# A change to a kernel

A Trainium2 kernel in raw Bass. Each change is traced through the code before it is run; then its result is given, and at the end why.

## The inputs

From the reference program:

~~~python
D_MODEL = 1024
BATCH = 1
SEQ = 512
DEPTH = 2
CHUNK = 64
N_MIXERS = 2
HEAD_DIM_GDN = 128
N_HEADS_GDN = D_MODEL // HEAD_DIM_GDN
GDN_DIM = N_HEADS_GDN * HEAD_DIM_GDN
CONV_K = 4
HEAD_DIM_FOX = 64
N_HEADS_FOX = D_MODEL // HEAD_DIM_FOX
FOX_DIM = N_HEADS_FOX * HEAD_DIM_FOX
Q_BLOCK = 128
N_GROUPS = 4
EXPERTS_PER_GROUP = 8
TOP_K = 2
D_EXPERT = D_MODEL // 4
EPS = 1e-6
kernel_name = 'hybrid_gdn_fox_hmoe_adaln'
_drawn_inputs = setup_inputs
def setup_inputs(seed: int = 0) -> dict:
    key = jax.random.key(seed)
    ks = jax.random.split(key, 24)
    nrm = lambda k, shape, s: jax.random.normal(k, shape, jnp.float32) * s
    n_a = (DEPTH + 1) // N_MIXERS
    n_b = DEPTH // N_MIXERS
    gdn_in = 4 * GDN_DIM + 2 * N_HEADS_GDN
    fox_in = 4 * FOX_DIM + N_HEADS_FOX
    dt = jnp.exp(jax.random.uniform(ks[7], (n_a, N_HEADS_GDN), jnp.float32,
                                    minval=math.log(1e-3), maxval=math.log(1e-1)))
    return {
        'x': nrm(ks[0], (BATCH, SEQ, D_MODEL), 1.0),
        'c': nrm(ks[1], (BATCH, D_MODEL), 1.0),
        'ada_w': nrm(ks[2], (DEPTH, D_MODEL, 6 * D_MODEL), 0.5 * D_MODEL ** -0.5),
        'ada_b': nrm(ks[3], (DEPTH, 6 * D_MODEL), 0.02),
        'gdn_w_in': nrm(ks[4], (n_a, D_MODEL, gdn_in), D_MODEL ** -0.5),
        'gdn_conv': nrm(ks[5], (n_a, CONV_K, 3 * GDN_DIM), CONV_K ** -0.5),
        'gdn_a_log': jnp.log(jax.random.uniform(ks[6], (n_a, N_HEADS_GDN), jnp.float32, minval=1.0, maxval=16.0)),
        'gdn_dt_bias': dt + jnp.log(-jnp.expm1(-dt)),
        'gdn_norm': 1.0 + nrm(ks[8], (n_a, HEAD_DIM_GDN), 0.02),
        'gdn_w_out': nrm(ks[9], (n_a, GDN_DIM, D_MODEL), GDN_DIM ** -0.5),
        'fox_w_in': nrm(ks[10], (n_b, D_MODEL, fox_in), D_MODEL ** -0.5),
        'fox_b_f': 3.0 + nrm(ks[11], (n_b, N_HEADS_FOX), 0.5),
        'fox_q_norm': 1.0 + nrm(ks[12], (n_b, HEAD_DIM_FOX), 0.02),
        'fox_k_norm': 1.0 + nrm(ks[13], (n_b, HEAD_DIM_FOX), 0.02),
        'fox_w_out': nrm(ks[14], (n_b, FOX_DIM, D_MODEL), FOX_DIM ** -0.5),
        'moe_w_group': nrm(ks[15], (DEPTH, D_MODEL, N_GROUPS), D_MODEL ** -0.5),
        'moe_b_group': nrm(ks[16], (DEPTH, N_GROUPS), 0.01),
        'moe_w_router': nrm(ks[17], (DEPTH, D_MODEL, N_GROUPS * EXPERTS_PER_GROUP), D_MODEL ** -0.5),
        'moe_b_router': nrm(ks[18], (DEPTH, N_GROUPS * EXPERTS_PER_GROUP), 0.01),
        'moe_w_gate_up': nrm(ks[19], (DEPTH, N_GROUPS, EXPERTS_PER_GROUP, D_MODEL, 2 * D_EXPERT), D_MODEL ** -0.5),
        'moe_w_down': nrm(ks[20], (DEPTH, N_GROUPS, EXPERTS_PER_GROUP, D_EXPERT, D_MODEL), D_EXPERT ** -0.5),
        'final_norm': 1.0 + nrm(ks[21], (D_MODEL,), 0.02),
    }
def setup_inputs(seed=0):
    import zlib
    import numpy as np
    out = dict(_drawn_inputs(seed))
    spreads = {}
    factors = {'gdn_norm': 6.449,
     'fox_b_f': 21.624,
     'fox_q_norm': 33.433,
     'fox_k_norm': 30.823,
     'moe_b_group': 30.096,
     'moe_b_router': 26.563,
     'final_norm': 7.515}
    for name, (base, spread) in spreads.items():
        noise = np.random.default_rng([zlib.crc32(name.encode()), seed]).standard_normal(out[name].shape)
        drawn = base * np.exp(spread * noise) if base else spread * noise
        out[name] = __import__('jax').numpy.asarray(drawn.astype(out[name].dtype))
    for name, factor in factors.items():
        out[name] = (out[name] * factor).astype(out[name].dtype)
    return out
~~~

## The kernel

This version passes the check below. Parts that the changes do not touch are left out, as marked.

~~~python
from contextlib import ExitStack
import numpy as np
import concourse.bass as bass
from concourse import mybir
F32 = mybir.dt.float32
F32R = mybir.dt.float32r
I32 = mybir.dt.int32
ALU = mybir.AluOpType
ACT = mybir.ActivationFunctionType
AX_X = mybir.AxisListType.X
P = 128
T, D = 512, 1024
NT, KD = T // P, D // P
H = 8
# ... lines 15 to 17 left out
CONV = 4
LEVELS = 7
EPS = 1e-6
ADA_W = 256
ADA_FIRST = 8
ADA_PER_HEAD = 5
# ... lines 24 to 33 left out
class Link:
    def __init__(self, eng, sem, passed=None):
        self.eng, self.sem, self.base, self.k, self.passed = eng, sem, 0, 0, passed
    def __call__(self, ins):
        self.k += 1
        ins.then_inc(self.sem, 1)
        self.eng.wait_ge(self.sem, self.base + self.k)
        if self.passed is not None and not isinstance(self.base, int):
            self.eng.sem_inc(self.passed, 1)
    def enter(self, i, per):
        self.start, self.per = self.base + self.k, per
        self.base, self.k = i * per + self.start, 0
    def leave(self, n):
        assert self.k == self.per, f"links per iteration: {self.k}"
        self.base, self.k = self.start + n * self.per, 0
def after(eng, sem, n):
    if not isinstance(n, int) or n > 0:
        eng.wait_ge(sem, n)
def build(nc, x, c, ada_w, ada_b, gdn_w_in, gdn_conv, gdn_a_log, gdn_dt_bias, gdn_norm, gdn_w_out,
# ... lines 53 to 55 left out
    with ctx:
# ... lines 57 to 62 left out
        def sem(name):
            return ctx.enter_context(nc.semaphore(name))
# ... lines 65 to 71 left out
        X = sb("X", [P, NT, D])
# ... lines 73 to 80 left out
        Dr = sb("Dr", [P, 2, 2048])
# ... lines 82 to 87 left out
        before = sb("before", [P, P])
# ... lines 89 to 92 left out
        cact = sb("cact", [P, KD])
# ... lines 94 to 100 left out
        taps = sb("taps", [P, 3 * CONV])
# ... lines 102 to 105 left out
        bias_row = sb("bias_row", [P, 2, ADA_W])
        ada_acc = sb("ada_acc", [P, 2, ADA_W])
# ... lines 108 to 136 left out
        def first_item(a):
            flat = Wr[:, 1:4].rearrange("p s k n -> p (s k n)")
            v = flat[:, a * 2048:(a + 1) * 2048] if a < 6 else Dr[:, a - 6, :]
            return v.rearrange("p (k n) -> p k n", k=KD)
        cv = Carve(after_ot)
        cin = [cv(T + CONV - 1) for _ in range(2)]
# ... lines 143 to 153 left out
        S = cv(P)
# ... lines 155 to 160 left out
        vraw, eg, vS, sgate, on = cv(NT, P), cv(NT, P), cv(NT, P), cv(NT, P), cv(NT, P)
# ... lines 162 to 202 left out
        sidx = cv(3, 1, dt=I32)
        gidx_i = cv(4, 1, dt=I32)
        place2 = cv(2 * NT, P)
        Y = [arena[:, a:a + NT * D].rearrange("p (n d) -> p n d", n=NT) for a in (0, 8 * D)]
        PS = [ctx.enter_context(nc.psum_tensor(f"PS{i}", [P, 512], F32)) for i in range(8)]
        consts = sem("consts")
        small_in, small2_in = sem("small_in"), sem("small2_in")
        x_in = sem("x_in")
        cols_ps, cols_ok = sem("cols_ps"), sem("cols_ok")
        act_setup = sem("act_setup")
        dve_link, act_link, pool_link = sem("dve_link"), sem("act_link"), sem("pool_link")
        pool_passed, dve_passed = sem("pool_passed"), sem("dve_passed")
        ada_in = sems("ada_in", 2)
        ada_first = sems("ada_first", ADA_FIRST // 2)
        ada_sum2 = sem("ada_sum2")
        ada_ps, ada_rowok = sem("ada_ps"), sem("ada_rowok")
        ada_out = sems("ada_out", 2)
        bc_in = sem("bc_in")
        gate_in = sem("gate_in")
        mix_w = sems("mix_w", 2)
        moe_w = sems("moe_w", 4)
        moe_d = sems("moe_d", 2)
        n_rs, n_h, n_tr, n_ta, n_tb = sem("n_rs"), sem("n_h"), sem("n_tr"), sem("n_ta"), sem("n_tb")
        h_hi, h_lo = sem("h_hi"), sem("h_lo")
        w_hi, w_lo, w_lo_pool = sem("w_hi"), sem("w_lo"), sem("w_lo_pool")
        x_out, x_back = sem("x_out"), sem("x_back")
        proj_ps = sem("proj_ps")
        ev_pj = sem("ev_pj")
        conv_ok = sem("conv_ok")
# ... lines 232 to 242 left out
        wo_ps, wo_ok, y1_ok = sem("wo_ps"), sem("wo_ok"), sem("y1_ok")
# ... lines 244 to 265 left out
        def _(sp):
            def load(dst, src, s):
                sp.dma_start(dst, src).then_inc(s, 16)
            def ada_load(a, layer, col, free_sem, free_n):
                slot = a % 2
                after(sp, free_sem, free_n)
                load(Dr[:, slot, :].rearrange("p (k n) -> p k n", k=KD), ada_v[layer, :, :, ds(col, ADA_W)], ada_in[slot])
                load(bias_row[0:1, slot, :], ada_b[layer:layer + 1, ds(col, ADA_W)], ada_in[slot])
# ... lines 274 to 278 left out
            load(rows_in[0:CONV * 24, :], gdn_conv.rearrange("a j (m p) -> (a j m) p", p=P), small_in)
# ... lines 280 to 288 left out
            for a in range(ADA_FIRST):
# ... lines 290 to 300 left out
            sp.wait_ge(ada_ps, ADA_FIRST)
            section_loads(gdn_w_in, 1, 1, mix_w[1])
            def expert_load(i, e, slot):
                load(Wr[:, slot], moe_w_gate_up[i].rearrange("g e (k p) n -> (g e) p k n", p=P)[ds(e, 1)]
                     .rearrange("a p k n -> p (a k) n"), moe_w[slot])
            def down_load(i, e, slot):
                load(Dr[:, slot, :].rearrange("p (k n) -> p k n", k=2),
                     moe_w_down[i].rearrange("g e (k p) n -> (g e) p k n", p=P)[ds(e, 1)]
                     .rearrange("a p k n -> p (a k) n"), moe_d[slot])
            def ada_of_head(d, par, between):
                for q in range(ADA_PER_HEAD):
                    if q == 2:
                        between()
                    a = par + q
                    layer, col = (0, (d * 2 + 8 + q) * ADA_W) if q < 2 else (1, (d * 3 + (q - 2)) * ADA_W)
                    n = d * ADA_PER_HEAD + q - 1
                    if isinstance(n, int) and n <= 0:
                        ada_load(a, layer, col, ada_ps, ADA_FIRST)
                    else:
                        ada_load(a, layer, col, ada_sum2, n)
            def head_load(h, slot):
                sp.wait_ge(proj_ps, (h - 1) * 4)
                section_loads(gdn_w_in, h, slot, mix_w[slot])
            def out_load(w, nh, slot, s):
                load(Wr[:, slot], w[0].rearrange("(k p) n -> p k n", p=P)[:, :, nh * 512:nh * 512 + 512], s)
            def after_projection(layer):
                sp.wait_ge((proj_ps, fpj_ps)[layer], 4 * H)
                out_load((gdn_w_out, fox_w_out)[layer], 1, 1, mix_w[1])
                if layer == 0:
                    load(X[:], x.rearrange("a (n p) d -> p (a n) d", p=P), x_back)
                else:
                    sp.wait_ge(x_out, 16 * NT)
                    load(X[:], x_rows.rearrange("(n p) d -> p n d", p=P), x_back)
                for e in range(2):
                    expert_load(layer, e, e + 2)
# ... lines 336 to 339 left out
            with sp.Fori(0, 2) as j:
# ... lines 341 to 345 left out
            def sublayer_rows(layer):
                for s in range(2):
                    if layer == 0:
                        sp.wait_ge(ada_out[s], 8 * ADA_PER_HEAD * H)
                if layer == 1:
                    sp.wait_ge(wo_ok, WO)
                load(gateB[:], ada_rows[layer, 2 * D:3 * D].partition_broadcast(P), gate_in)
                sp.wait_ge(n_h, 4 * 2 * layer + 4)
                load(shiftB[:], ada_rows[layer, 3 * D:4 * D].partition_broadcast(P), bc_in)
                load(scaleB[:], ada_rows[layer, 4 * D:5 * D].partition_broadcast(P), bc_in)
            def experts(i):
                m = M
                B = i * NE
                if i == 0:
                    sp.wait_ge(ada_sum2, ADA_PER_HEAD * H)
                for e in range(2):
                    down_load(i, e, e)
                sp.wait_ge(wo_ps, i * 2 * NT + NT)
                expert_load(i, 2, 0)
                for n in range(NT):
                    sp.wait_ge(n_h, 4 * (2 * i + 1) + n + 1)
                    load(h_rows[i][n * P:n * P + P, :], hrow[n % 2], hr_out[n % 2])
                    if n == 1:
                        sp.wait_ge(wo_ps, (i + 1) * 2 * NT)
                        expert_load(i, 3, 1)
                sp.wait_ge(wo_ok, i * WO + 2 * NT)
                load(gateB[:], ada_rows[i, 5 * D:6 * D].partition_broadcast(P), gate_in)
                with sp.Fori(0, NE // 4 - 1) as j:
                    for u in range(4):
# ... lines 375 to 386 left out
                down_slot = Dr[:, 0, :].rearrange("p (k n) -> p k n", k=2)
# ... lines 388 to 401 left out
                with sp.If(n_x > 1):
                    with sp.Fori(1, n_x) as j:
# ... lines 404 to 426 left out
            for n in range(NT):
                sp.wait_ge(wo_ok, 2 * NT + n + 1)
                load(x_rows[n * P:n * P + P, :], X[:, n, :], x_out)
            with sp.Fori(0, 3) as j:
# ... lines 431 to 445 left out
        def _(pe):
# ... lines 447 to 472 left out
            for a in range(ADA_FIRST):
# ... lines 474 to 477 left out
                for k in range(KD):
                    mm(PS[2 + a % 2][:, 0:ADA_W], cact[:, k:k + 1].to_broadcast([P, P]), first_item(a)[:, k, :],
                       start=(k == 0), stop=False)
                mm(PS[2 + a % 2][:, 0:ADA_W], ones[0:1, :], bias_first[:, a * ADA_W:(a + 1) * ADA_W],
                   start=False, stop=True).then_inc(ada_ps, 1)
# ... lines 483 to 493 left out
            def project(s, slot, a, b):
                for f in range(a, b):
                    m, k = f // KD, f % KD
                    if f == 0:
                        if isinstance(s, int) and s < 2:
                            pe.wait_ge(w_lo_pool, KD * (s + 1))
                        else:
                            pe.wait_ge(w_lo, (s - 1) * KD)
                    if m == 0 and isinstance(s, int) and s == 0:
                        pe.wait_ge(h_lo, k + 1)
                    if k == 0:
                        n = s * 4 + (m - 1)
                        after(pe, ev_pj, n)
                    last = mm3(PS[m % 2][:], Whi[:, slot * KD + k, m * P:m * P + P], Wlo[:, slot * KD + k, m * P:m * P + P],
                               hHi[:, k, :], hLo[:, k, :], k)
                    if k == KD - 1:
                        last.then_inc(proj_ps, 1)
            project(0, 0, 0, KD)
            pe.wait_ge(decay_dve, 2)
            mm(PS[5][:, 0:32], upto[:], la, start=True, stop=True)
            mm(PS[5][:, 32:64], ones[:], la, start=True, stop=True).then_inc(decay_ps, 1)
            def ada_item(d, q, par):
                pe.wait_ge(ada_sum2, d * 5 + (q + 1))
                if q == 0:
                    pe.wait_ge(kd_ok, d + 1)
                else:
                    pe.wait_ge(ada_rowok, d * 5 + (ADA_FIRST + q))
                mm(PS[2][0:1, 0:ADA_W], ones[:, 0:1], ada_acc[:, (par + q) % 2, :], start=True, stop=True).then_inc(ada_ps, 1)
            def delta(d, fill, par):
                pe.wait_ge(row_ok, d + 1)
                after(pe, ada_rowok, d * 5 + ADA_FIRST)
                after(pe, ro_ok, d)
                for n in range(NT):
                    mm(tile(PS[2], n), lah[:, 0, n:n + 1].to_broadcast([P, P]), upto[:], start=True, stop=True)
                for n in range(NT):
                    last = mm(tile(PS[3], n), lah[:, 1, n:n + 1].to_broadcast([P, P]), ident[:], start=True, stop=True)
                last.then_inc(gb_ps, 1)
                fill(0, 5)
# ... lines 532 to 558 left out
                for l in range(1, LEVELS):
# ... lines 560 to 570 left out
                    if l in ADA_LEVELS:
                        ada_item(d, ADA_LEVELS.index(l), par)
# ... lines 573 to 587 left out
                for n in range(NT):
# ... lines 589 to 595 left out
                    if n == 2:
                        ada_item(d, 3, par)
# ... lines 598 to 611 left out
                ada_item(d, 4, par)
# ... lines 613 to 616 left out
            def out_part(layer, w_sem, ready, fills):
                def fill(a, b):
                    for f in range(2 * (KD - 1) * a // fills, 2 * (KD - 1) * b // fills):
                        u, k = f // (KD - 1), f % (KD - 1)
                        if f == 0:
                            pe.wait_ge(ready, H - 1)
                            pe.wait_ge(w_sem[0], (layer + 1) * MIX_W)
                            out_banks_free(layer)
                        mm(PS[u][:], tile(OT[:, k, :], u), Wr[:, 0, k, :], start=(k == 0), stop=False)
                return fill
            def out_banks_free(layer):
                pe.wait_ge(ev_pj if layer == 0 else fev, 4 * H)
            project(0, 0, KD, 4 * KD)
            def step(s, slot):
                delta(s - 1, lambda a, b: project(s, slot, a, b), 1 - slot)
            step(1, 1)
            with pe.Fori(0, 3) as j:
                step(j * 2 + 2, 0)
                step(j * 2 + 3, 1)
            delta(H - 1, out_part(0, mix_w, ot_ok, 4 * KD), 1)
            pe.wait_ge(ada_rowok, ADA_FIRST + ADA_PER_HEAD * H)
            def out_projection(layer, w_sem, ready, ready_n):
                pe.wait_ge(ready, ready_n)
                base = layer * WO
                for nh in range(2):
                    pe.wait_ge(w_sem[nh], (layer + 1) * MIX_W)
                    for n in range(NT):
# ... lines 644 to 649 left out
                        if u >= NT + 2:
                            norm_transposes(2 * layer + 1, u - NT - 2)
                for n in range(2):
                    narrow(2 * layer + 1, [n], routW[:, layer], NG + NE)
                    norm_transposes(2 * layer + 1, n + 2)
                narrow(2 * layer + 1, [2, 3], routW[:, layer], NG + NE).then_inc(r_ps, 1)
            def experts(i):
# ... lines 657 to 689 left out
                def down(e, u, w_n):
                    pe.wait_ge(m["at"], e + (B + 1))
                    pe.wait_ge(moe_d[u], w_n * 16 + 8 * B)
                    if not isinstance(e, int) or e > 0:
                        pe.wait_ge(m["ya"], e + B)
                        pe.wait_ge(m["yb"], e + B)
                    for nh in range(2):
                        for k in range(2):
                            last = mm(PS[6 + nh][:], acT[u][:, k, :],
                                      Dr[:, u, k * D + nh * 512:k * D + nh * 512 + 512], start=(k == 0), stop=(k == 1))
# ... lines 700 to 714 left out
                with pe.Fori(0, 6) as j:
# ... lines 716 to 728 left out
                with pe.If(n_x > 0):
                    with pe.Fori(0, n_x) as j:
# ... lines 731 to 744 left out
                        for nh in range(2):
                            for k in range(2):
                                last = mm(PS[6 + nh][:], acT[0][:, k, :],
                                          Dr[:, 0, k * D + nh * 512:k * D + nh * 512 + 512], start=(k == 0), stop=(k == 1))
# ... lines 749 to 767 left out
            def project_pair(p, slot, a, b):
                for f in range(a, b):
                    if f == 0:
                        pe.wait_ge(w_lo_pool, p * KD + 3 * KD)
                    if f < 16:
                        m, k = f // KD, f % KD
                        if m == 0 and isinstance(p, int) and p == 0:
# ... lines 775 to 844 left out
            with pe.Fori(0, 3) as j:
# ... lines 846 to 851 left out
        def _(act):
            A = nc.scalar.activation
# ... lines 854 to 859 left out
            def rsqrt(dst, src, scale, bias, tmp=None):
                tmp = dst if tmp is None else tmp
                link(A(tmp, src, ACT.Ln, bias=eps_ap[0:dst.shape[0]], scale=scale))
                return A(dst, tmp, ACT.Exp, bias=bias, scale=-0.5)
            def scaled_rows(phase, n):
                i = phase // 2 - 1
                act.wait_ge(y_in[n], 32 * (i + 1))
                nc.scalar.mul(Y[0][:, n, :], Y[0][:, n, :], w1[:, n:n + 1]).then_inc(y1_ok, 1)
            def weights_hi(slot, pieces):
                for k in pieces:
                    cp(Whi[:, slot * KD + k, :], Wr[:, slot, k, :]).then_inc(w_hi, 1)
            def h_parts(phase):
                act.wait_ge(n_h, 4 * phase + NT)
                if phase:
                    act.wait_ge(x_out, 16 * NT)
                act.wait_ge(n_tb, 4 * phase + NT)
                act.wait_ge(n_ta, 4 * phase + NT)
                for k in range(KD):
                    cp(hHi[:, k, :], hT[:, k, :]).then_inc(h_hi, 1)
            def rstd_tile(phase, n):
                link(A(sq_junk, X[:, n, :], ACT.Square, accum_out=ss[:, n:n + 1]))
                rsqrt(rstd[:, n:n + 1], ss[:, n:n + 1], 1.0 / D, 0.0, ss[:, n:n + 1]).then_inc(n_rs, 1)
            def norm(phase):
                for n in range(NT):
                    if phase in (2, 4):
                        if n == 0:
                            scaled_rows(phase, 0)
                        if n < NT - 1:
                            scaled_rows(phase, n + 1)
# ... lines 889 to 901 left out
            A(cact[:], cols[:, 96:104], ACT.Silu).then_inc(act_setup, 1)
# ... lines 903 to 905 left out
            for a in range(ADA_FIRST):
                act.wait_ge(ada_ps, a + 1)
                to, col = (shiftB, a * ADA_W) if a < 4 else (scaleB, (a - 4) * ADA_W)
                A(to[:, col:col + ADA_W], PS[2 + a % 2][:, 0:ADA_W], ACT.Identity,
# ... lines 910 to 927 left out
            def take_product(s, m):
# ... lines 929 to 933 left out
                cp(cin[m % 2][:, CONV - 1:], PS[m % 2][:]).then_inc(ev_pj, 1)
# ... lines 935 to 937 left out
            def delta(d, take, par, w_n=None):
                log_exp_tables()
                act.wait_ge(ss_ps, d * 2 + 1)
                rsqrt(sqk, PS[4][:], 1.0, 0.0).then_inc(rr_ok, 1)
                act.wait_ge(ss_ps, d * 2 + 2)
                rsqrt(sqq, PS[5][:], 1.0, eps_c[:, 2:3]).then_inc(rr_ok, 1)
                act.wait_ge(diff_ok, d + 1)
                A(egB, PS[2][:], ACT.Exp).then_inc(egb_ok, 1)
                act.wait_ge(msk_ok, d + 1)
                A(dT, dT, ACT.Exp).then_inc(dT_ok, 1)
                take(0)
                act.wait_ge(x1_ps, d + 1)
                cp(Xi, PS[5][:]).then_inc(x1_ok, 1)
                for l in range(1, LEVELS):
                    act.wait_ge(p_ps, d * 6 + l)
                    cp(Pp, PS[4][:]).then_inc(p_ok, 1)
                    if l == 4:
                        take(1)
                    if w_n is not None:
                        if l == 1:
                            act.wait_ge(mix_w[par], w_n * 64)
                        weights_hi(par, PIECES[l])
                    if l in ADA_LEVELS:
                        ada_item(d, ADA_LEVELS.index(l), par)
                act.wait_ge(wt_ps, d + 1)
                cp(nWT, PS[4][:]).then_inc(wt_ok, 1)
                for n in range(NT):
                    act.wait_ge(vn_ps, d * 4 + (n + 1))
                    cp(vnew[:, n % 2, :], PS[5][:, 0:P]).then_inc(vn_ok, 1)
                    if n == 2:
                        take(2)
                        ada_item(d, 3, par)
                act.wait_ge(o_ps, d + 1)
                A(osq, PS[7][:], ACT.Square).then_inc(osq_ok, 1)
                ada_item(d, 4, par)
                act.wait_ge(sso_ps, d + 1)
                rsqrt(rB, PS[3][:], 1.0 / P, 0.0).then_inc(ro_ok, 1)
            def ada_item(d, q, par):
                slot = (par + q) % 2
                act.wait_ge(ada_ps, d * 5 + (ADA_FIRST + q + 1))
                after(act, ada_out[slot], ada_stored(d, q, par))
                cp(ada_row[:, slot, :], PS[2][0:1, 0:ADA_W]).then_inc(ada_rowok, 1)
                act.wait_ge(ada_rowok, d * 5 + (ADA_FIRST + q + 1))
                layer, col = (0, (d * 2 + 8 + q) * ADA_W) if q < 2 else (1, (d * 3 + (q - 2)) * ADA_W)
                act.dma_start(ada_rows[layer:layer + 1, ds(col, ADA_W)], ada_row[:, slot, :]).then_inc(ada_out[slot], 16)
            def ada_stored(d, q, par):
                if isinstance(d, int):
                    return 16 * ((5 * d + q) // 2)
                return (d * 5 + (q - (par + q) % 2)) * 8
            def step(s, slot, w_n=None):
                delta(s - 1, lambda m: take_product(s, m), (slot + 1) % 2, w_n)
                end_of_step(s)
            def end_of_step(s):
# ... lines 991 to 994 left out
                for m in range(3):
                    ins = A(qkv[m], qkv[m], ACT.Silu)
                link(ins)
# ... lines 998 to 1005 left out
            with act.Fori(0, 2) as j:
                link.enter(j, 8)
                step(j * 2 + 2, 0, j + 2)
                step(j * 2 + 3, 1, j + 3)
                link.leave(2)
            step(6, 0, 4)
            step(7, 1)
            delta(7, lambda m: None, 1)
            def experts(i):
# ... lines 1015 to 1020 left out
                def rows(e, u):
                    act.wait_ge(m["xt_ps"], e + (B + 1))
                    if not isinstance(e, int) or e >= 2:
                        act.wait_ge(m["gu_ps"], e + (B - 1))
                    cp(xgT[u][:, 0:4, :], PS[2][:].rearrange("p (k j) -> p k j", k=4)).then_inc(m["xt_a"], 1)
                def silu(e, u):
                    act.wait_ge(m["gu_ps"], e + (B + 1))
                    if not isinstance(e, int) or e >= 2:
                        act.wait_ge(m["ac"], e + (B - 1))
                    A(sg[u], PS[u][:, 0:DE], ACT.Silu).then_inc(m["sg"], 1)
                def act_turned(e, u):
                    act.wait_ge(m["at_ps"], e + (B + 1))
                    if not isinstance(e, int) or e >= 2:
# ... lines 1034 to 1042 left out
                def step(e, q, y_n, more=True):
                    silu(e, q % 2)
                    if not isinstance(e, int) or e >= 1:
# ... lines 1046 to 1054 left out
                with act.Fori(0, 6) as j:
# ... lines 1056 to 1066 left out
                with act.If(n_x > 0):
                    with act.Fori(0, n_x) as j:
# ... lines 1069 to 1084 left out
            def take_pair(p, m):
                act.wait_ge(fpj_ps, p * 4 + (m + 1))
                if m < 2:
# ... lines 1088 to 1090 left out
                    ins = cp(qkr[m], PS[m][:])
                else:
# ... lines 1093 to 1098 left out
                    ins = A(eg[:, lo:lo + 2, :], ap[:, :, P:2 * P], ACT.Exp, scale=-1.0)
                ins.then_inc(fev, 1)
            def attend(p, take, par, w_n=None):
# ... lines 1102 to 1110 left out
                for u in range(8):
# ... lines 1112 to 1129 left out
                    if w_n is not None:
                        if u == 0:
                            act.wait_ge(mix_w[par], MIX_W + w_n * 64)
                        weights_hi(par, (u,))
# ... lines 1134 to 1144 left out
            with act.Fori(0, 2) as j:
                link.enter(j, 4)
                pair_step(j * 2 + 2, 0, j + 2)
                pair_step(j * 2 + 3, 1, j + 3)
                link.leave(2)
# ... lines 1150 to 1155 left out
        def _(dve):
            TT, TS, STT = nc.vector.tensor_tensor, nc.vector.tensor_scalar, nc.vector.scalar_tensor_tensor
# ... lines 1158 to 1172 left out
            def scale_one(phase):
                dve.wait_ge(bc_in, 32 * phase)
                link(TS(scaleB[:], scaleB[:], 1.0, None, ALU.add))
            def h_tile(phase, n):
# ... lines 1177 to 1181 left out
                link(STT(out=hrow[n % 2], in0=X[:, n, :], scalar=rstd[:, n:n + 1], in1=scaleB[:], op0=ALU.mult, op1=ALU.mult))
                TT(hrow[n % 2], hrow[n % 2], shiftB[:], ALU.add).then_inc(n_h, 1)
# ... lines 1184 to 1186 left out
            dve.wait_ge(ada_rowok, ADA_FIRST)
# ... lines 1188 to 1199 left out
            link(TT(hn(t_ab), ab[:, :, 0:H], dtb[:].unsqueeze(1).to_broadcast([P, NT, H]), ALU.add))
# ... lines 1201 to 1205 left out
            link(STT(out=la, in0=t_ab, scalar=0.0, in1=t_ab2, op0=ALU.max, op1=ALU.add))
            dve.wait_ge(act_setup, 2)
            link(TT(hn(la), hn(la), nega[:].unsqueeze(1).to_broadcast([P, NT, H]), ALU.mult))
            link(TS(beta, beta, 1.0, None, ALU.add))
# ... lines 1210 to 1215 left out
            STT(out=nbeg, in0=nbeg, scalar=-1.0, in1=beta, op0=ALU.mult, op1=ALU.mult).then_inc(decay_dve, 1)
# ... lines 1217 to 1219 left out
            def conv(s, m, taps_now=range(CONV)):
                src = cin[m % 2]
                for j in taps_now:
                    tap = taps[:, j * 3 + m:j * 3 + m + 1]
                    if j == 0:
                        dve.wait_ge(row_ok, s + 1)
                        dve.wait_ge(ev_pj, s * 4 + (m + 1))
                        link(TS(qkv[m], src[:, 0:T], tap, None, ALU.mult))
                    else:
                        ins = STT(out=qkv[m], in0=src[:, j:j + T], scalar=tap, in1=qkv[m], op0=ALU.mult, op1=ALU.add)
                        if j < CONV - 1:
                            link(ins)
                        else:
                            ins.then_inc(conv_ok, 1)
            def delta(d, s, split=True):
                after(dve, ot_ok, d)
                dve.wait_ge(gb_ps, d + 1)
                TT(t4(dT), t4(PS[2][:]), hcol(gc, d), ALU.subtract).then_inc(diff_ok, 1)
                dve.wait_ge(rr_ok, d * 2 + 1)
                TT(khat, qkv[1], sqk, ALU.mult)
                dve.wait_ge(rr_ok, d * 2 + 2)
                TT(qhat, qkv[0], sqq, ALU.mult).then_inc(hat_ok, 1)
                dve.wait_ge(hat_ok, d + 1)
                TT(kb, khat, PS[3][:], ALU.mult).then_inc(kb_ok, 1)
                dve.wait_ge(egb_ok, d + 1)
                TT(qg, qhat, egB, ALU.mult).then_inc(qg_ok, 1)
                dve.wait_ge(v_ps, d + 1)
                TT(t4(vb), t4(PS[6][:]), hcol(beta, d), ALU.mult).then_inc(vb_ok, 1)
                dve.wait_ge(k_ps, d + 1)
# ... lines 1249 to 1255 left out
                TT(t4(XiT), t4(nt[0]), ident[:].unsqueeze(1).to_broadcast([P, NT, P]), ALU.add).then_inc(xt_ok, 1)
                dve.wait_ge(qk_ps, d + 1)
                TT(qkT, PS[4][:], dT, ALU.mult).then_inc(qkt_ok, 1)
                for l in range(1, LEVELS):
                    lv = d * (2 * LEVELS - 3) + 2 * l
                    if l < LEVELS - 1:
                        dve.wait_ge(lv_ps, lv - 1)
                        TT(Xi, Xi, PS[5][:], ALU.add).then_inc(lv_ok, 1)
                    dve.wait_ge(lv_ps, lv if l < LEVELS - 1 else lv - 1)
                    TT(XiT, XiT, PS[6][:], ALU.add).then_inc(lv_ok, 1)
                    for k in PIECES[l] if split else ():
                        dve.wait_ge(w_hi, d * KD + (2 * KD + k + 1))
                        at = ds((d % 2) * KD + k, 1)
                        TT(Wlo[:, at, :], Wr[:, 0:2].rearrange("p s k n -> p (s k) n")[:, at, :], Whi[:, at, :],
                           ALU.subtract).then_inc(w_lo, 1)
                    if s is not None and l in (2, 3):
                        conv(s, 0, (2 * l - 4, 2 * l - 3))
                    if s is not None and l in (5, 6):
                        conv(s, 1, (2 * l - 10, 2 * l - 9))
                for n in range(NT - 1):
                    dve.wait_ge(s_ps, d * 3 + (n + 1))
                    if n == 0:
                        cpv(S, PS[6][:, 0:P]).then_inc(s_ok, 1)
                    else:
                        dve.wait_ge(s_ok, d * 3 + n)
                        STT(out=S, in0=S, scalar=egl[:, ds(d * NT + n, 1)], in1=PS[6][:, 0:P],
                            op0=ALU.mult, op1=ALU.add).then_inc(s_ok, 1)
                if s is not None:
                    conv(s, 2)
                dve.wait_ge(ro_ok, d + 1)
                link(STT(out=t1, in0=PS[7][:], scalar=cols[:, 104:105], in1=rB, op0=ALU.mult, op1=ALU.mult))
                TT(OT[:, ds(d, 1), :].rearrange("p a t -> p (a t)"), t1, gate_s, ALU.mult).then_inc(ot_ok, 1)
            for m in range(3):
                conv(0, m)
            delta(0, 1)
            with dve.Fori(1, H - 2) as d:
                link.enter(d - 1, 2 + 3 * (CONV - 1))
                delta(d, d + 1)
                link.leave(H - 3)
            delta(H - 2, H - 1, split=False)
            delta(H - 1, None, split=False)
            def out_projection(layer):
                phase = 2 * layer + 1
                dve.wait_ge(x_back, 16 * (layer + 1))
                dve.wait_ge(gate_in, 16 * (2 * layer + 1))
                scale_one(phase)
                for u in range(2 * NT):
                    nh, n = u // NT, u % NT
                    cs = slice(nh * 512, nh * 512 + 512)
                    dve.wait_ge(wo_ps, layer * 2 * NT + u + 1)
                    if u > 0:
                        dve.wait_ge(wo_ok, layer * WO + u)
                    link(TT(ymul, PS[u % 2][:], gateB[:, cs], ALU.mult))
                    TT(X[:, n, cs], X[:, n, cs], ymul, ALU.add).then_inc(wo_ok, 1)
                    if u > NT:
# ... lines 1311 to 1317 left out
            def route(i):
# ... lines 1319 to 1322 left out
                link(TT(lg, PS[6][:, 0:NT * (NG + NE)].rearrange("p (n c) -> p n c", n=NT),
                        routB[:, i, :].unsqueeze(1).to_broadcast([P, NT, NG + NE]), ALU.add))
                grp, exp_l = lg[:, :, 0:NG], lg[:, :, NG:]
                def first_max(src, w, mval, onehot, scratch):
                    link(red(mval, src, AX_X, ALU.max))
                    link(TT(scratch, src, b4(mval, w), ALU.is_equal))
                    link(STT(out=scratch, in0=scratch, scalar=-1000.0, in1=iot(w), op0=ALU.mult, op1=ALU.add))
# ... lines 1330 to 1336 left out
                link(TS(e4(tmp32), g_of, -NEG, NEG, ALU.mult, ALU.add))
                link(TT(el, el, tmp32, ALU.add))
                first_max(el, NE, m1, oh1, tmp32)
                link(STT(out=el, in0=oh1, scalar=4 * NEG, in1=el, op0=ALU.mult, op1=ALU.add))
                first_max(el, NE, m2, oh2, tmp32)
                TS(both[:, NT * NE:], oh1[:, 0, :], 0.0, None, ALU.mult)
                TT(both[:, 0:NT * NE].rearrange("p (n e) -> p n e", n=NT), oh1, oh2, ALU.add).then_inc(r_both, 1)
                TT(e21, m2, m1, ALU.subtract).then_inc(r_both, 1)
                dve.wait_ge(r_e, i + 1)
                link(red(gz, gidx, AX_X, ALU.add))
                link(nc.vector.reciprocal(gp, gz))
                link(TS(w1, e21, 1.0, None, ALU.add))
# ... lines 1349 to 1354 left out
                for k, oh in enumerate((oh1, oh2)):
                    link(TT(tmp32, PS[5][:, 0:NT * NE].rearrange("p (n e) -> p n e", n=NT), oh, ALU.mult))
                    link(red(posf[:, k, :], tmp32, AX_X, ALU.add))
                place_slots(i, 0)
                slot_table(i, 0, 1)
            def place_slots(i, b):
                if b > 0:
                    dve.wait_ge(r_pos, NT * i + b)
                    link(TS(posb, posf, -float(b * P), None, ALU.add))
# ... lines 1364 to 1366 left out
                for u in range(2 * NT):
                    ins = TS(place[:, u, :], iota_r[:], (posb if b else posf)[:, u // NT, u % NT:u % NT + 1], None, ALU.is_equal)
                ins.then_inc(r_pos, 1)
            def further_items(i):
# ... lines 1371 to 1374 left out
                for b in range(2, NT):
                    link(STT(out=over_n, in0=cnt, scalar=b * P + 0.5, in1=over_n, op0=ALU.is_gt, op1=ALU.add))
                row, col = iota_e[:].unsqueeze(2).to_broadcast([P, NE, NE]), iota_e[:].unsqueeze(1).to_broadcast([P, NE, NE])
                link(TT(lt, col, row, ALU.is_lt))
                link(TT(lt, lt, over_n.unsqueeze(1).to_broadcast([P, NE, NE]), ALU.mult))
                link(red(before_n, lt, AX_X, ALU.add))
# ... lines 1381 to 1383 left out
                link(STT(out=item_s, in0=item_d, scalar=-0.5, in1=item_s, op0=ALU.is_gt, op1=ALU.mult))
                link(TT(item_v, item_s, wide(iota_e[:]), ALU.mult))
                link(red(item_f[:, 0, :], item_v, AX_X, ALU.add))
                link(TT(item_v, item_s, item_d, ALU.mult))
                link(red(item_f[:, 1, :], item_v, AX_X, ALU.add))
                link(TS(item_f[:, 2, :], item_f[:, 1, :], float(NE), float(NE), ALU.mult, ALU.add))
                link(TT(item_f[:, 1, :], item_f[:, 2, :], item_f[:, 0, :], ALU.add))
                link(red(mi[:, 0:1], over_n, AX_X, ALU.add))
                cpv(nextra, mi[:, 0:1])
                cpv(item_i, item_f[:, 0:2, :].rearrange("p a j -> p (a j)")).then_inc(idx_ok, 1)
            def slot_table(i, b0, b1):
# ... lines 1395 to 1397 left out
                link(STT(out=slot_f[:, cs], in0=PS[5][:, 256 + b0 * NE:256 + b1 * NE], scalar=-1.0, in1=slot_t[:, cs], op0=ALU.add, op1=ALU.add))
                cpv(slot_i[:, cs], slot_f[:, cs])
                link(TS(slot_t[:, cs], slot_f[:, cs], T - 0.5, float(-T), ALU.is_ge, ALU.mult))
                ins = TT(slot_g[:, cs], slot_f[:, cs], slot_t[:, cs], ALU.add)
                if b0 == 0:
                    ins.then_inc(idx_ok, 1)
                else:
                    link(ins)
            def experts(i):
                m = M
                B = i * NE
                def rows(e, u):
                    dve.wait_ge(m["xt_ps"], e + (B + 1))
                    if not isinstance(e, int) or e >= 2:
                        dve.wait_ge(m["gu_ps"], e + (B - 1))
                    cpv(xgT[u][:, 4:8, :], PS[3][:].rearrange("p (k j) -> p k j", k=4)).then_inc(m["xt_b"], 1)
                def product(e, u):
                    dve.wait_ge(m["sg"], e + (B + 1))
                    if not isinstance(e, int) or e >= 2:
# ... lines 1417 to 1423 left out
                def step(e, q, y_n, more=True):
                    product(e, q % 2)
                    if not isinstance(e, int) or e >= 1:
# ... lines 1427 to 1436 left out
                with dve.Fori(0, 6) as j:
# ... lines 1438 to 1447 left out
                with dve.If(n_x > 0):
                    with dve.Fori(0, n_x) as j:
# ... lines 1450 to 1460 left out
            def combine(i):
# ... lines 1462 to 1467 left out
                for n in range(NT):
                    dve.wait_ge(y1_ok, NT * i + n + 1)
                    link(STT(out=Y[1][:, n, :], in0=Y[1][:, n, :], scalar=w2[:, n:n + 1], in1=Y[0][:, n, :], op0=ALU.mult, op1=ALU.add))
                    link(TT(Y[1][:, n, :], Y[1][:, n, :], gateB[:], ALU.mult))
                    TT(X[:, n, :], X[:, n, :], Y[1][:, n, :], ALU.add).then_inc(wo_ok, 1)
# ... lines 1473 to 1477 left out
            def finish_tile(phase, n):
# ... lines 1479 to 1482 left out
                else:
                    dve.wait_ge(n_rs, 4 * phase + n + 1)
                    STT(out=X[:, n, :], in0=X[:, n, :], scalar=rstd[:, n:n + 1], in1=shiftB[:], op0=ALU.mult, op1=ALU.mult).then_inc(fin_ok, 1)
# ... lines 1486 to 1490 left out
            link(TT(tf1.rearrange("p (n c) -> p n c", n=NT), PS[6][:, 0:NT * 2 * H].rearrange("p (n c) -> p n c", n=NT),
                    bfb[:].unsqueeze(1).to_broadcast([P, NT, 2 * H]), ALU.add))
# ... lines 1493 to 1496 left out
            STT(out=lf, in0=tf1, scalar=0.0, in1=tf2, op0=ALU.min, op1=ALU.subtract).then_inc(decay_dve, 1)
# ... lines 1498 to 1500 left out
            def attend(p):
                dve.wait_ge(fev, p * 4 + 4)
                after(dve, on_ok, p)
                link(TS(eg, eg, 1.0, None, ALU.add))
                nc.vector.reciprocal(sgate, eg).then_inc(sgt_ok, 1)
                dve.wait_ge(fr_ok, p * 2 + 1)
                STT(out=qh, in0=qkr[0], scalar=cols[:, 105:106], in1=sqr[0], op0=ALU.mult, op1=ALU.mult).then_inc(qkh_ok, 1)
                dve.wait_ge(fr_ok, p * 2 + 2)
                STT(out=kh, in0=qkr[1], scalar=cols[:, 106:107], in1=sqr[1], op0=ALU.mult, op1=ALU.mult).then_inc(qkh_ok, 1)
                for u in range(8):
# ... lines 1511 to 1517 left out
                    link(nc.vector.tensor_tensor_reduce(out=sS[u % 2][:, 0:w], in0=PS[2 + u % 2][:, 0:w],
                                                        in1=cbT[a][:, offs[qt]:offs[qt] + w], scale=1.0, scalar=3 * NEG,
                                                        op0=ALU.add, op1=ALU.max, accum_out=mx[:, u:u + 1]))
# ... lines 1521 to 1531 left out
            with dve.Fori(1, H) as p:
                link.enter(p - 1, 11)
                attend(p)
                link.leave(H - 1)
# ... lines 1536 to 1540 left out
        def _(pool):
# ... lines 1542 to 1546 left out
            g.memset(bias_row[:], 0.0).then_inc(consts, 1)
# ... lines 1548 to 1569 left out
            def weights_lo(slot, n, pieces=range(KD)):
                for k in pieces:
                    pool.wait_ge(w_hi, n + (k + 1))
                    at = ds(slot * KD + k, 1)
                    if not isinstance(slot, int):
# ... lines 1575 to 1579 left out
            for u in range(2):
                g.memset(cin[u][:, 0:CONV - 1], 0.0)
            def head_rows(s):
                after(pool, conv_ok, s * 3)
                if not isinstance(s, int):
                    passed()
                g.tensor_copy(taps[:].unsqueeze(2), cols[:, 0:3 * CONV * KD].rearrange("p (c h) -> p c h", h=KD)[:, :, ds(s, 1)])
                g.tensor_copy(lah[:, 0, :], la[:, ds(s * NT, NT)])
                g.tensor_copy(lah[:, 1, :], beta[:, ds(s * NT, NT)]).then_inc(row_ok, 1)
            def ada_item(d, q, par):
                slot = (par + q) % 2
                if isinstance(d, int):
                    n_in = 32 * ((5 * d + q) // 2 + 1)
                else:
                    n_in = (d * 5 + (q + 2 - slot)) * 16
                pool.wait_ge(ada_in[slot], n_in)
                passed()
                after(pool, ada_ps, d * 5 + (ADA_FIRST + q - 1))
                passed()
                w = Dr[:, slot, :].rearrange("p (k n) -> p k n", k=KD)
                link(g.tensor_tensor(w, w, cact[:].unsqueeze(2).to_broadcast([P, KD, ADA_W]), ALU.mult))
                for half in (4, 2, 1):
                    link(g.tensor_tensor(w[:, 0:half], w[:, 0:half], w[:, half:2 * half], ALU.add))
                ins = g.tensor_tensor(ada_acc[:, slot, :], w[:, 0, :], bias_row[:, slot, :], ALU.add)
                ins.then_inc(ada_sum2, 1)
            def delta(d, s, par):
                pool.wait_ge(diff_ok, d + 1)
                passed()
                g.affine_select(out=t4(dT), in_=t4(dT), pattern=[[0, NT], [1, P]], compare_op=ALU.is_ge, fill=NEG,
                                base=0, channel_multiplier=-1).then_inc(msk_ok, 1)
                ada_item(d, 0, par)
                pool.wait_ge(at_ok, d + 1)
                for l in range(1, LEVELS):
                    if l == LEVELS - 1:
                        pool.wait_ge(qk_ps, d + 1)
                        passed()
                    g.tensor_tensor(t4(nt[l]), t4(aT), negmask[:, l:l + 1, :].to_broadcast([P, NT, P]), ALU.mult).then_inc(nt_ok, 1)
                if s is not None:
                    head_rows(s)
                ada_item(d, 1, par)
                ada_item(d, 2, par)
                ada_item(d, 3, par)
                ada_item(d, 4, par)
            pool.wait_ge(cols_ok, 1)
            pool.wait_ge(act_setup, 1)
            head_rows(0)
            weights_lo(1, KD)
            delta(0, 1, 0)
            with pool.Fori(0, 3) as j:
                link.enter(j, 2 * ADA_PER_HEAD * 4)
                delta(j * 2 + 1, j * 2 + 2, 1)
                delta(j * 2 + 2, j * 2 + 3, 0)
                link.leave(3)
            delta(7, None, 1)
            def experts(i):
                m = M
                B = i * NE
                rows_of = h_rows[i]
                pool.sem_inc(MX[i]["next"], 1)
                pool.wait_ge(wo_ps, (i + 1) * 2 * NT)
                for u in range(4):
                    ins = g.memset(xg[u], 0.0)
                link(ins)
                pool.wait_ge(idx_ok, 2 * i + 1)
# ... lines 1644 to 1680 left out
                with pool.Fori(1, NE // 4 - 1) as j:
# ... lines 1682 to 1688 left out
                with pool.If(n_x > 0):
                    pool.wait_ge(m["xt_ps"], B + NE)
                    with pool.Fori(0, n_x) as j:
# ... lines 1692 to 1714 left out
            def attend(p, split=True):
# ... lines 1716 to 1731 left out
                if split:
# ... lines 1733 to 1735 left out
            with pool.Fori(1, H - 2) as p:
                attend(p)
            for p in range(H - 2, H):
                attend(p, split=False)
# ... lines 1740 to 1758 left out
~~~

## The check

Each version is built for the chip and then run in the instruction-level simulator with its race detector on. The run must end, and the outputs must be finite and agree with the reference within bounds. A version can fail by a data race, a semaphore race, a deadlock, NaN or inf, wrong values, a read of memory that it has not written, or a refusal by the build. The simulator fills memory that was never written with NaN and refuses most reads of bytes that still belong to an earlier tile.

## Change 1, to the kernel above

~~~diff
--- before.py
+++ after.py
@@ -871,7 +871,7 @@
             def h_parts(phase):
                 act.wait_ge(n_h, 4 * phase + NT)
                 if phase:
-                    act.wait_ge(x_out, 16 * NT)
+                    pass
                 act.wait_ge(n_tb, 4 * phase + NT)
                 act.wait_ge(n_ta, 4 * phase + NT)
                 for k in range(KD):
~~~

### Trace

1. The diff has one hunk, in ACT's `h_parts(phase)`. `act.wait_ge(x_out, 16 * NT)`, taken when `phase` is nonzero, becomes `pass`. Touched: semaphore `x_out`, and the start of the eight copies `cp(hHi[:, k, :], hT[:, k, :]).then_inc(h_hi, 1)`. No shape, PSUM bank, count or increment changes.

2. Who raises `x_out`? Near the end of SP's program for layer 0, for n = 0..3: `sp.wait_ge(wo_ok, 2 * NT + n + 1)` and then `load(x_rows[n * P:n * P + P, :], X[:, n, :], x_out)`. The `wo_ok` waits are for 9, 10, 11, 12. Each DMA reads one X tile, 128 partitions by 4096 bytes, and adds 16 on completion. The total is 64 = `16 * NT`, so the removed wait asked for all four stores to have finished reading X.

3. Who still waits on `x_out`? In the printed lines, only SP's `after_projection(1)`: `sp.wait_ge(x_out, 16 * NT)` before `load(X[:], x_rows..., x_back)`. That stands after `sp.wait_ge((proj_ps, fpj_ps)[layer], 4 * H)`, so after layer 1's projection, which itself consumes hHi. It comes too late to order the hHi write. The change starves no wait and no increment goes missing, so no deadlock follows from it.

4. Why should a copy from hT to hHi care about a store that reads X? The declaration of hHi is in omitted lines. The printed code does say what happens to X's bytes. After the layer 0 projection SP does `load(X[:], x.rearrange(...), x_back)`, reloading the original input although it was loaded once already. After the layer 1 projection X is reloaded from `x_rows`. DVE's `out_projection` begins with `dve.wait_ge(x_back, 16 * (layer + 1))` before adding into X. So X's contents are given up across each projection and restored after it.

5. Which buffer takes the space? Sizes: X is 4 * 1024 * 4 = 16384 bytes per partition; hHi is indexed by KD = 8 pieces of T = 512 columns, 8 * 512 * 4 = 16384 bytes. They match. The buffer is live exactly from `h_parts` to the end of projection, the interval in which X is lost. `h_parts` also takes `act.wait_ge(n_h, 4 * phase + NT)`; the transposed tiles `n_ta` and `n_tb` already follow the h rows, so that wait makes most sense as the end of DVE's reads of X in `h_tile`. The pair of waits n_h and x_out thus covers DVE's reads of X and the stores' reads. The overlay is inferred, not printed.

6. First trip, phase 0: the removed branch was not taken, and the original only waited on n_h >= 4, n_tb >= 4 and n_ta >= 4. No store of X exists yet. Nothing changes for layer 0.

7. Phase 2: remaining waits are n_h >= 12, n_tb >= 12, n_ta >= 12. Does any of these imply the stores' completion? n_h 12 comes from DVE's `TT(hrow..., shiftB..., ALU.add).then_inc(n_h, 1)`, after `link(STT(... in0=X[:, n, :] ...))`. These read X after `combine` wrote it, and the store also only reads X; neither depends on the other. n_ta and n_tb come from the hT evacuations, downstream of n_h.

8. Could shift and scale rows for phase 2 carry the order? `scale_one` waits `bc_in` >= 64, fed by SP loads. Their phase 2 issue point is not printed. Even when issued after the stores on SP, the Trainium skill's DMA page says completion is not FIFO per issuing engine, and only the full semaphore count shows a DMA is done. So no order arises from `bc_in` either.

9. Follow k = 0 in phase 2: ACT writes hHi piece 0, under the overlay bytes 0..2047 of X tile 0, while the store of `X[:, 0, :]` may still be in flight; pieces 6 and 7 fall on X tile 3, whose store is issued latest, after `wo_ok` reaches 12. The DMA read and the ACT write of the same SBUF have no edge between them. If the bytes mix, `x_rows` receives normalised pieces and the later reload corrupts X, but the unordered pair is met first.

10. Weighing: no new operand, no shape change, no wait without increments. The removed line is the only printed order between the x_out stores and the reuse of X for hHi. The forecast is a data race, SP's DMA reads of X against ACT's hHi writes in phase 2; wrong values would rank second. What remains open is the unseen placement of hHi and any unseen wait on `x_out`.

Verdict before the run: it fails with a data race (chance of passing: 6 in 100).

### Result

The version failed with a data race.

~~~text
RaceCondition: Single-core race (core 0)
WRITE(hHi_49) without proper synchronization with prior op READ(X) that updates x_out to 16, but this WRITE only waited on x_out >= 0. The prior op is SDMA packets on HWDGE queue of SP (qSPDynamicHW) engines 0,1,2,3,4,5,6,7,8,9,10,11,12,13,14,15 (#237 on engine 0).
Prior Instruction I-596 :  SP DMACopy wait:S[wo_ok]>=9 out=[dt.float32@x_rows_set:[[1024, 128], [1, 1024]]] in=[dt.float32@X_set:[[4096, 128], [1, 1024]]] queue=qSPDynamicHW mode=Copy oob_is_err=True cce_op=AluOpType.bypass single_packet=False ant_dge_precooked=True  update:S[x_out]+=16
Current Instruction I-6132 : ACT TensorCopy wait:S[n_ta]>=12 out=[dt.float32r@hHi_49_set:[[4096, 128], [1, 512]]] in=[dt.float32@hT_set:[[4096, 128], [1, 512]]]  update:S[h_hi]++1
~~~

## Trying a fix

Step 9 found it: I-596, SP's read of X behind `wo_ok` 9, against I-6132, ACT's first hHi copy, holding `x_out` >= 0. A repair must order all 64 `x_out` counts before phase 2's copies; DVE's twelfth `n_h`, which ACT already awaits, can carry that.

~~~diff
--- before.py
+++ after.py
@@ -1181,4 +1181,6 @@
                         dve.wait_ge(hr_out[n % 2], 16 * (2 * (phase // 2) + n // 2))
                 link(STT(out=hrow[n % 2], in0=X[:, n, :], scalar=rstd[:, n:n + 1], in1=scaleB[:], op0=ALU.mult, op1=ALU.mult))
+                if phase == 2 and n == NT - 1:
+                    dve.wait_ge(x_out, 16 * NT)
                 TT(hrow[n % 2], hrow[n % 2], shiftB[:], ALU.add).then_inc(n_h, 1)
             def take_tile(phase, n):
~~~

DVE raises `n_h` to 12 only after `x_out` reaches 64, so ACT's `n_h` wait orders every hHi copy after the four reads, without its own `x_out` wait. By then `combine` has raised `wo_ok` to 12, so the stores can be issued. The new risk is a deadlock if SP calls `sublayer_rows(1)`, which waits for `n_h` 12, before the stores; their graded waits from 9 make that unlikely. A pass is expected. Chance of passing: 86 in 100.

The patched version passed the check.

The run confirms that DVE's wait orders the four stores before ACT's copies without deadlock; the patched version was not run on a chip. The forecast guessed at left-out lines for the place of `sublayer_rows(1)`. The patch cures the fault but adds more order than needed: the last `n_h` add and its transposes lose their overlap with the stores. A wait just before the copies would hold less, but would restore ACT's own wait.

## Why change 1 failed

The rule that decides is that a write must be ordered after every earlier read of the same bytes. The stores' full `x_out` count gives that order, since, as the Trainium skill's DMA page says, the full count shows that a DMA is done. Before the change, ACT's own wait for all four stores protected the shared bytes. A chip is exposed too: nothing holds ACT back while a store still reads X, so `x_rows`, later reloaded into X, may take hHi's data. Whether it would on a given run is not run.

The trace in hindsight. The forecast was right. Step 9 decided it, with steps 2 and 7, which hold. Step 5's "The overlay is inferred, not printed" rested on left-out lines; the message's READ(X) against WRITE(hHi_49) settles it. It also settles step 10's doubt about an unseen wait on `x_out`: "only waited on x_out >= 0". Step 8 errs in its reason: within one ring a later packet's write comes after an earlier packet's read, so the full count of a load issued after the stores on all of the stores' rings would show their reads finished too; the message shows that no such order held here. The wrong values ranked second were not reached; in the patched version DVE's wait before the last `n_h` of phase 2 closes the way to them.

To carry over. When a wait on a DMA store's completion semaphore is removed, find what the store reads and who next writes those bytes, including buffers of another name that fit the same space; waits on compute engines that merely read the same data do not show that the store has finished.
